# A change to a kernel

A Trainium2 kernel in Tile for eight cores. Each change is traced through the code before it is run; then its result is given, and at the end why.

## The inputs

From the reference program:

~~~python
D_MODEL = 1024
BATCH = 1
SEQ = 512
DEPTH = 2
N_A = DEPTH // 2
N_B = DEPTH - N_A
CONV_W = 3
HEAD_DIM = 64
N_HEADS = D_MODEL // HEAD_DIM
N_KV_HEADS = 4
GROUP = N_HEADS // N_KV_HEADS
WINDOW = 128
BLOCK = 128
ROT_DIM = HEAD_DIM // 4
ROPE_THETA = 500000.0
D_FF = ((8 * D_MODEL // 3 + 255) // 256) * 256
EPS = 1e-6
NEG = -1e30
kernel_name = "yoco_shortconv_swa_sink_hybrid"
_drawn_inputs = setup_float32
def setup_float32(seed: int = 0) -> dict:
    key = jax.random.key(0)
    ks = jax.random.split(key, 24)
    f32 = jnp.float32
    D, F = D_MODEL, D_FF
    QD = N_HEADS * HEAD_DIM
    KVD = N_KV_HEADS * HEAD_DIM
    def nrm(k, shape, fan_in):
        return jax.random.normal(k, shape, f32) * (fan_in ** -0.5)
    def gain(k, shape):
        return 1.0 + 0.05 * jax.random.normal(k, shape, f32)
    return {
        "x": jax.random.normal(ks[0], (BATCH, SEQ, D), f32),
        "a_pre_norm": gain(ks[1], (N_A, D)),
        "a_w_in": nrm(ks[2], (N_A, D, 3 * D), D),
        "a_conv_w": nrm(ks[3], (N_A, CONV_W, D), CONV_W),
        "a_w_out": nrm(ks[4], (N_A, D, D), D),
        "a_post_norm": gain(ks[5], (N_A, D)),
        "ffn_pre_norm": gain(ks[6], (DEPTH, D)),
        "ffn_w_gate_up": nrm(ks[7], (DEPTH, D, 2 * F), D),
        "ffn_w_down": nrm(ks[8], (DEPTH, F, D), F),
        "ffn_post_norm": gain(ks[9], (DEPTH, D)),
        "kv_norm": gain(ks[10], (D,)),
        "w_kv": nrm(ks[11], (D, 2 * KVD), D),
        "b_pre_norm": gain(ks[12], (N_B, D)),
        "b_w_q": nrm(ks[13], (N_B, D, QD), D),
        "b_sinks": 0.5 * jax.random.normal(ks[14], (N_B, N_HEADS), f32),
        "b_w_o": nrm(ks[15], (N_B, QD, D), QD),
        "b_post_norm": gain(ks[16], (N_B, D)),
    }
def setup_float32(seed=0):
    import zlib
    import numpy as np
    out = dict(_drawn_inputs(seed))
    spreads = {}
    factors = {'b_sinks': 5.944}
    for name, (base, spread) in spreads.items():
        noise = np.random.default_rng([zlib.crc32(name.encode()), seed]).standard_normal(out[name].shape)
        drawn = base * np.exp(spread * noise) if base else spread * noise
        out[name] = __import__('jax').numpy.asarray(drawn.astype(out[name].dtype))
    for name, factor in factors.items():
        out[name] = (out[name] * factor).astype(out[name].dtype)
    return out
def setup_inputs():
    return {k: jnp.asarray(v).astype(jnp.bfloat16) for k, v in setup_float32(0).items()}
~~~

## The kernel

This version passes the check below. Parts that the changes do not touch are left out, as marked.

~~~python
import numpy as np
import ml_dtypes
from contextlib import ExitStack
from concourse import mybir, bass
BF = mybir.dt.bfloat16
F32 = mybir.dt.float32
AF = mybir.ActivationFunctionType
OP = mybir.AluOpType
AX = mybir.AxisListType
ALL = ("core_a", "core_b", "hbm")
D = 1024
S = 512
KT = 8
C = 128
NCH = S // C
TP = 16
F = 2816
FS = 352
FP = 384
EPS = 1e-6
WARM = 11
def input_shard_spec():
    return {
        "a_w_out": (None, ALL, None),
        "a_conv_w": (None, None, ALL),
        "ffn_w_down": (None, ALL, None),
        "b_w_q": (None, None, ALL),
        "b_w_o": (None, ALL, None),
        "b_sinks": (None, ALL),
    }
def _tables():
# ... lines 32 to 35 left out
    cs = np.concatenate([np.concatenate([cos, cos]), np.concatenate([sin, sin])], axis=1).astype(np.float32)
# ... lines 37 to 49 left out
    mask = np.zeros((128, 256), np.float32)
# ... lines 51 to 53 left out
    for p in range(128):
        sel[p // 16, p] = 1.0
    selp = (np.arange(128)[:, None] % 16 == np.arange(16)[None, :]).astype(np.float32)
    big = np.concatenate([perm, dup, rdup, sel, selp], axis=1).astype(ml_dtypes.bfloat16)
    ident = np.eye(128, dtype=np.float32).astype(ml_dtypes.bfloat16)
    pp = np.arange(128)
    blk = ((pp[:, None] % 16) == (pp[None, :] % 16)).astype(np.float32) / D
    mask = mask.astype(ml_dtypes.bfloat16)
    return cs, big, mask, ident, blk.astype(np.float32)
PRIO = [
    415, 467, 612, 578, 174, 167, 199, 424, 430, 632, 603, 496, 557, 378, 185, 231, 542, 583, 482, 195, 312, 298, 338,
    295, 345, 511, 490, 372, 488, 296, 562, 260, 494, 282, 615, 251, 343, 359, 287, 414, 362, 140, 431, 572, 351, 354,
    353, 213, 208, 465, 368, 358, 341, 463, 291, 191, 175, 538, 459, 408, 679, 592, 181, 246, 566, 304, 131, 432, 521,
    423, 187, 434, 340, 227, 479, 65, 395, 323, 274, 321, 156, 132, 258, 150, 74, 242, 450, 155, 272, 290, 203, 502,
    391, 534, 305, 124, 348, 445, 126, 335, 80, 180, 107, 158, 147, 327, 120, 277, 173, 273, 35, 401, 326, 357, 169,
    164, 409, 325, 587, 183, 422, 59, 60, 474, 216, 266, 104, 62, 69, 117, 138, 283, 39, 369, 61, 196, 375, 540, 464,
    324, 160, 497, 425, 553, 205, 279, 547, 223, 329, 460, 281, 585, 113, 586, 387, 546, 271, 310, 398, 590, 330, 374,
    253, 297, 300, 591, 303, 193, 85, 524, 286, 376, 620, 443, 379, 248, 394, 451, 436, 564, 611, 200, 404, 483, 444,
    681, 528, 506, 491, 350, 529, 481, 435, 470, 690, 762, 729, 771, 773, 763, 725, 759, 742, 775, 602, 688, 721, 717,
    744, 787, 670, 735, 743, 141, 503, 320, 268, 339, 252, 416, 152, 233, 118, 293, 94, 182, 64, 455, 509, 28, 178,
    316, 265, 238, 500, 115, 284, 264, 294, 262, 292, 129, 259, 495, 319, 377, 186, 249, 288, 437, 236, 816, 826, 819,
    829, 814, 821, 825, 813, 827, 828, 823, 818, 817, 822, 815, 824, 830, 820, 471, 736, 332, 531, 641, 629, 647, 677,
    627, 613, 607, 360, 643, 571, 440, 619, 336, 418, 789, 785, 738, 752, 774, 764, 776, 740, 750, 798, 780, 663, 765,
    727, 746, 791, 734, 745, 796, 716, 739, 778, 708, 650, 519, 747, 703, 702, 640, 730, 569, 713, 753, 701, 687, 692,
    301, 347, 623, 235, 344, 514, 371, 576, 532, 448, 405, 267, 472, 403, 634, 349, 549, 469, 589, 190, 400, 504, 772,
    799, 783, 809, 767, 782, 769, 751, 793, 748, 790, 811, 788, 777, 756, 726, 807, 800, 760, 749, 741, 801, 520, 159,
    656, 541, 513, 453, 551, 516, 441, 365, 608, 442, 454, 537, 660, 635, 278, 462, 367, 618, 600, 579, 526, 580, 458,
    527, 352, 492, 449, 429, 137, 498, 568, 188, 477, 554, 601, 639, 309, 648, 466, 313, 222, 384, 672, 669, 628, 676,
    724, 704, 718, 794, 664, 697, 707, 709, 696, 657, 659, 675, 700, 683, 649, 711, 667, 651, 665, 686, 567, 517, 781,
    685, 617, 419, 652, 473, 624, 565, 630, 485, 229, 212, 254, 128, 179, 103, 439, 373, 121, 49, 29, 315, 151, 399,
    189, 346, 244, 226, 119, 81, 225, 83, 163, 507, 125, 144, 410, 285, 108, 257, 42, 44, 100, 92, 184, 215, 598, 478,
    604, 563, 582, 515, 420, 577, 393, 438, 388, 545, 584, 364, 654, 428, 356, 552, 556, 486, 561, 558, 501, 544, 570,
    499, 621, 599, 723, 363, 480, 382, 555, 530, 484, 536, 58, 73, 122, 192, 51, 70, 26, 22, 82, 36, 130, 134, 84,
    250, 12, 54, 102, 47, 27, 34, 15, 114, 142, 43, 50, 79, 66, 99, 19, 56, 149, 24, 20, 71, 194, 57, 40, 476, 109,
    366, 269, 412, 311, 52, 30, 87, 318, 217, 328, 148, 247, 239, 308, 337, 41, 63, 53, 170, 261, 588, 237, 172, 240,
    533, 67, 21, 333, 210, 48, 23, 106, 95, 230, 218, 299, 493, 559, 275, 380, 157, 457, 489, 593, 145, 221, 389, 390,
    11, 276, 461, 232, 421, 161, 355, 523, 417, 525, 446, 197, 306, 510, 209, 334, 597, 452, 475, 411, 317, 802, 805,
    806, 797, 808, 770, 768, 810, 754, 812, 761, 786, 758, 766, 755, 795, 792, 804, 638, 596, 625, 468, 715, 661, 671,
    505, 560, 574, 653, 447, 710, 508, 633, 609, 645, 594, 680, 678, 575, 662, 626, 712, 605, 693, 668, 644, 728, 674,
    705, 694, 714, 383, 698, 720, 666, 673, 689, 642, 610, 522, 426, 695, 637, 543, 684, 699, 614, 719, 636, 581, 595,
    682, 234, 255, 487, 228, 89, 166, 98, 406, 110, 139, 402, 280, 76, 168, 72, 219, 136, 123, 211, 224, 77, 270, 245,
    37, 68, 127, 46, 112, 289, 256, 97, 220, 101, 135, 154, 105, 75, 25, 86, 55, 78, 116, 38, 45, 177, 96, 241, 153,
    91, 214, 407, 202, 111, 201, 314, 206, 176, 162, 413, 397, 165, 143, 622, 90, 133, 198, 361, 631, 331, 370, 243,
    456, 433, 88, 207, 518, 606, 550, 396, 573, 263, 386, 342, 302, 385, 322, 512, 539, 691, 757, 733, 706, 732, 737,
    784, 731, 722, 6, 9, 33, 8, 4, 7, 14, 17, 2, 13, 3, 1, 10, 16, 0, 32, 5, 18, 307, 171, 427, 146, 616, 392, 381,
    204, 535, 803, 779, 655, 658, 646, 548, 31, 93,
]
class Buf:
    def __init__(self, mk=None, val=None, res=None):
        self.mk, self.val, self.res = mk, val, res
        self.w, self.r = [], []
    def __call__(self):
        if self.val is None:
            self.val = self.mk()
        return self.val
class Op:
    __slots__ = ("eng", "dur", "fn", "deps", "res", "succ", "prio", "start", "end", "lat", "idx", "bias", "acc")
class Sched:
    HOP = 190
    BIAS = 3865
    def __init__(self):
        self.ops, self.cap, self.chunk, self.stage = [], {}, 0, 0
    def res(self, cls, cap):
        self.cap[cls] = cap
        return (cls, object())
    def op(self, eng, dur, fn, r=(), w=(), banks=(), lat=0):
        o = Op()
        o.eng, o.dur, o.fn, o.lat = eng, dur, fn, lat
        o.res = list(dict.fromkeys(b.res for b in [*r, *w, *banks] if b.res is not None))
        o.acc = list(dict.fromkeys(b.res for b in [*r, *w] if b.res is not None and b.res[0] == "bank"))
        o.succ, o.start, o.end, o.idx = [], None, None, len(self.ops)
        o.bias = (self.chunk, self.stage)
        deps = []
        for b in r:
            deps += b.w
        for b in w:
            deps += b.r
        o.deps = list(dict.fromkeys(deps))
        for b in r:
            b.r.append(o)
        for b in w:
            b.w.append(o)
        for d in o.deps:
            d.succ.append(o)
        self.ops.append(o)
        return o
    HOPS = {("PE", "PE"): 60, ("PE", "ACT"): 197, ("PE", "DVE"): 197, ("DVE", "ACT"): 128, ("DVE", "POOL"): 155,
            ("DVE", "PE"): 163, ("ACT", "DVE"): 152, ("ACT", "PE"): 187, ("ACT", "POOL"): 155, ("POOL", "DVE"): 70,
            ("POOL", "Q"): 0, ("Q", "PE"): 0}
    def delay(self, d, o):
        return d.lat + self.HOPS.get((d.eng, o.eng), self.HOP if d.eng != o.eng else 130)
    WIN, DUTY = 3400, 0.8
    def gaps(self, order):
        pe = [o for o in order if o.eng == "PE"]
        span = [(o.start, o.end) for o in pe]
        res = {}
        for a, b in zip(pe, pe[1:]):
            if b.start - a.end < 160 or a.end < 6000:
                continue
            lo, hi = a.end - self.WIN / 2, b.start + self.WIN / 2
            busy = sum(max(0, min(e, hi) - max(s, lo)) for s, e in span) / (hi - lo)
            if busy < self.DUTY:
                n = int((b.start - a.end - 60) * 0.75 / 66)
                if n:
                    res[b] = n
        return res
    def run(self):
        left = {o: len(o.deps) for o in self.ops}
        topo = [o for o in self.ops if not left[o]]
        for o in topo:
            for s in o.succ:
                left[s] -= 1
                if not left[s]:
# ... lines 167 to 229 left out
        return order, max(o.end for o in order)
def kernel(tc, ins, outs):
# ... lines 232 to 240 left out
    with ExitStack() as st:
        W = st.enter_context(tc.sbuf_pool(name="W", bufs=1))
        K = st.enter_context(tc.sbuf_pool(name="K", bufs=1))
        X = st.enter_context(tc.sbuf_pool(name="X", bufs=1))
        T = st.enter_context(tc.sbuf_pool(name="T", bufs=1))
        T3 = st.enter_context(tc.sbuf_pool(name="T3", bufs=1))
        JK = st.enter_context(tc.sbuf_pool(name="JK", bufs=4))
        SM = st.enter_context(tc.sbuf_pool(name="SM", bufs=1))
        PS = st.enter_context(tc.psum_pool(name="PS", bufs=1))
        PF = st.enter_context(tc.psum_pool(name="PF", bufs=1))
        NB = {T: 2, T3: 4, SM: 6}
        def tile(pool, shape, dt, name):
            r = sch.res(name, NB[pool])
            return Buf(lambda: pool.tile(shape, dt, tag=f"{name}{sch.slot[r]}", name=name), res=r)
        def bank(dt=F32):
            n = 512 if dt == F32 else 1024
            r = sch.res("bank", 7)
            return Buf(lambda: PS.tile([128, n], dt, tag=f"bank{sch.slot[r]}", name="bank"), res=r)
        sch = Sched()
        op = sch.op
        def ext(t, b):
            op("EXT%d" % len(sch.ops), t, None, w=[b])
        identt = K.tile([128, 128], BF, name="ident")
        cb = K.tile([128, 528], BF, name="cb")
        blk = K.tile([128, 128], F32, name="blk")
        ident = identt[:]
        perm, dup, rdup = cb[:, 0:128], cb[:, 128:256], cb[:, 256:384]
        sel, selp = cb[0:8, 384:512], cb[:, 512:528]
        mk = K.tile([128, 2, 257], BF, name="mk")
        ctab = K.tile([128, S], F32, name="ctab")
        stab = K.tile([128, S], F32, name="stab")
        xoa = X.tile([128, NCH, 128], BF, name="xoa")
        xo = [xoa[:, c, :] for c in range(NCH)]
        xt0 = X.tile([128, D], BF, name="xt0")
        GN = ["a_pre", "kv", "b_pre", "a_post", "f_pre0", "f_pre1", "f_post0", "f_post1", "b_post"]
        gr = K.tile([8, 9, 128], BF, name="gr")
        cw = K.tile([3, 128], BF, name="cw")
        sk = K.tile([128, 2], BF, name="sk")
        zero = K.tile([128, 1], F32, name="zero")
        warm = K.tile([128, 1], F32, name="warm")
        mhalf = K.tile([128, 1], F32, name="mhalf")
        fill = K.tile([128, 128], BF, name="fill")
        fb = PF.tile([128, 128], F32, name="fb")
# ... lines 284 to 289 left out
        g_apre = K.tile([128, 128], BF, name="g_apre")
        win = W.tile([128, KT, 384], BF, name="win")
        wout = W.tile([128, D], BF, name="wout")
        wgu = [W.tile([128, KT, 2, FP], BF, name=f"wgu{l}") for l in range(2)]
        wdn = [W.tile([128, 3, D], BF, name=f"wdn{l}") for l in range(2)]
# ... lines 295 to 304 left out
        wq = W.tile([128, KT, 128], BF, name="wq")
        wkv = W.tile([128, KT, 128], BF, name="wkv")
        wo = W.tile([128, D], BF, name="wo")
        kvh = pid // 2
        B_xo, B_cw = [Buf() for _ in range(NCH)], Buf()
        B_g0, B_g1, B_g2, B_win, B_wout, B_cb, B_blk, B_sp = (Buf() for _ in range(8))
        B_wi = [Buf() for _ in range(3)]
        B_gu, B_dn = [Buf(), Buf()], [Buf(), Buf()]
        B_id, B_xt0, B_ga, B_mk, B_wk, B_wq, B_tab, B_wo = (Buf() for _ in range(8))
# ... lines 314 to 317 left out
        def load(xfer, w, out_ap, in_fn, win=None):
# ... lines 319 to 324 left out
            def go():
                d = nc.sync.dma_start(out=out_ap, in_=in_fn())
                rec[0] = d
                deps = ([loads[i - win][0].ins.name] if win and i >= win else []) + (anchor[-1:] if win else [])
                for n in deps:
                    tc.add_manual_dep(d.ins, n, mybir.DependencyInfo(mybir.DependencyClass.Sync,
                                                                     mybir.DependencyReason.DATA), reason="pace the loads")
# ... lines 332 to 334 left out
        def load_win(j):
            load(1460, B_wi[j], win[:, :, j * 128:(j + 1) * 128],
                 lambda: ins["a_w_in"][0, :, bass.ds(pid * 128 + j * 1024, 128)].rearrange("(k p) n -> p k n", p=128))
        def grow(i, src, b):
            load(12, b, gr[:, i, :], lambda: src.rearrange("(k p) -> k p", p=128))
        def load_ffn(l, win):
            for k in range(0, KT, 2):
                for j in range(2):
                    load(535, B_gu[l], wgu[l][:, k:k + 2, j, 0:FS],
                         lambda k=k, j=j: ins["ffn_w_gate_up"][l, k * 128:(k + 2) * 128, bass.ds(pid * FS + j * F, FS)]
                         .rearrange("(k p) n -> p k n", p=128), win=win)
            for i in range(3):
                n = 96 if i == 2 else 128
                load(780, B_dn[l], wdn[l][0:n, i, :], lambda i=i, n=n: ins["ffn_w_down"][l, i * 128:i * 128 + n, :], win=win)
        def load_xo(c):
            load(185, B_xo[c], xo[c], lambda: x[0, bass.ds(pid * TP + c * C, TP), :].rearrange("t (k c) -> k t c", k=KT))
# ... lines 351 to 380 left out
        def filler(n):
            for _ in range(n):
                nc.tensor.matmul(fb[:, :], lhsT=fill[:], rhs=fill[:], start=True, stop=True)
        for _ in range(WARM):
            op("PE", 535, lambda: filler(5))
        gcol = K.tile([128, 4, 8], F32, name="gcol")
        grep = K.tile([128, 6, 128], BF, name="grep")
        B_gcol, B_gcol1, B_grep, B_grep1, B_dw = Buf(), Buf(), Buf(), Buf(), Buf()
        dw = K.tile([128, 3, 128], BF, name="dw")
# ... lines 390 to 392 left out
        op("PE", 100, lambda: nc.tensor.matmul(pb()[:, 0:8], lhsT=gr[:, 0, :], rhs=ident[0:8, 0:8], start=True, stop=True),
           r=[B_g0, B_id], w=[pb])
        op("DVE", 70, lambda: nc.vector.tensor_copy(gcol[:, 0, :], pb()[:, 0:8]), r=[pb], w=[B_gcol])
        op("PE", 100, lambda: nc.tensor.matmul(pbc()[:, 0:3], lhsT=cw[:, :], rhs=ident[0:3, 0:3], start=True, stop=True),
           r=[B_cw, B_id], w=[pbc])
        op("DVE", 70, lambda: nc.vector.tensor_copy(gcol[:, 3, 0:3], pbc()[:, 0:3]), r=[pbc], w=[B_gcw])
        op("DVE", 480, lambda: [nc.vector.tensor_scalar(dw[:, i, :], ident, gcol[:, 3, i:i + 1], None, OP.mult)
                                for i in range(3)], r=[B_gcw, B_id], w=[B_dw])
        def f():
            for i in (1, 2):
                nc.tensor.matmul(pb1()[:, i * 8:i * 8 + 8], lhsT=gr[:, i, :], rhs=ident[0:8, 0:8], start=True, stop=True)
        sch.chunk = 3
        op("PE", 200, f, r=[B_g2], w=[pb1])
        op("DVE", 145, lambda: (nc.vector.tensor_copy(gcol[:, 1, :], pb1()[:, 8:16]),
                                nc.vector.tensor_scalar(gcol[:, 2, :], pb1()[:, 16:24], 0.125, None, OP.mult)),
           r=[pb1], w=[B_gcol1])
        sch.chunk = 0
        op("PE", 240, lambda: nc.tensor.matmul(pb2()[:, 0:384], lhsT=sel, rhs=gr[:, 3:6, :], start=True, stop=True),
           r=[B_g1, B_cb], w=[pb2])
        op("PE", 240, lambda: nc.tensor.matmul(pb3()[:, 0:384], lhsT=sel, rhs=gr[:, 6:9, :], start=True, stop=True),
           r=[B_g2, B_cb], w=[pb3])
        op("DVE", 480, lambda: nc.vector.tensor_copy(grep[:, 0:3, :], pb2()[:, 0:384].rearrange("p (i c) -> p i c", i=3)),
           r=[pb2], w=[B_grep])
        op("DVE", 480, lambda: nc.vector.tensor_copy(grep[:, 3:6, :], pb3()[:, 0:384].rearrange("p (i c) -> p i c", i=3)),
           r=[pb3], w=[B_grep1])
        G = {n: grep[:, i, :] for i, n in enumerate(GN[3:])}
        G["a_pre"] = g_apre[:]
        BG = {n: B_grep if i < 3 else B_grep1 for i, n in enumerate(GN[3:])}
        BG["a_pre"] = B_ga
        sch.chunk = 3
        wqg = W.tile([128, KT, 128], BF, name="wqg")
        wkvg = W.tile([128, KT, 128], BF, name="wkvg")
        B_wf, B_sk = Buf(), Buf()
# ... lines 426 to 431 left out
        op("DVE", 70, lambda: nc.vector.tensor_copy(mk[:, :, 256:257], sk[:].unsqueeze(2)), r=[B_mk], w=[B_sk])
        sch.chunk = 0
        h = [K.tile([128, 128], F32, name=f"h_{c}") for c in range(NCH)]
        B_h = [Buf() for _ in range(NCH)]
        cu = X.tile([128, 2 + S], BF, name="cu")
        nc.vector.memset(cu[:, 0:2], 0.0)
        B_cu = [Buf() for _ in range(NCH)]
        QK = [X.tile([128, 2, 128], BF, name=f"QK{c}") for c in range(NCH)]
        vp = [X.tile([128, 64], BF, name=f"vp{c}") for c in range(NCH)]
        B_QK = [Buf() for _ in range(NCH)]
        B_vp = [Buf() for _ in range(NCH)]
        rcv, hT, B_rcv, B_hT = {}, {}, {}, {}
        for c in range(NCH):
            if c:
                hT["x", c] = X.tile([128, KT, 128], BF, name=f"hTx_{c}")
                B_hT["x", c] = [Buf(), Buf()]
            for s_ in range(4):
                rcv[s_, c] = X.tile([128, KT, 128], BF, name=f"rcv{s_}_{c}")
                hT[s_, c] = X.tile([128, D] if s_ == 3 else [128, KT, 128], BF, name=f"hT{s_}_{c}")
                B_rcv[s_, c], B_hT[s_, c] = Buf(), Buf() if s_ == 3 else [Buf(), Buf()]
        shared = [t[:] for t in rcv.values()] + [t[:] for t in hT.values()]
        with tc.collective(replica_groups=[list(range(8))], shared_outs=shared, sems=18 * NCH) as cc:
            semi = iter(cc.sems)
            def a2a(s_, c, src, hf):
                sem = next(semi)
                dst = rcv[s_, c][:, :, hf * 64:(hf + 1) * 64]
                inc = cc.remote_dma_broadcast_einops(dst, src()[:, :, hf * 64:(hf + 1) * 64], remote_sem=sem,
                                                      rearrange="R (u v) S f -> S (R v) u f", sizes={"v": TP})
                cc.wait_inc(sem, inc, acquire=[dst])
            def ag(s_, c, src, hf=0):
                sem = next(semi)
                if s_ == 3:
                    dst = hT[s_, c][:]
                    inc = cc.remote_dma_broadcast_einops(dst, src, remote_sem=sem,
                                                         repeat="R (k t) c -> S (R t) (k c)", sizes={"k": KT})
                else:
                    dst = hT[s_, c][:, :, hf * 64:(hf + 1) * 64]
                    inc = cc.remote_dma_broadcast_einops(dst, src[:, hf * 64:(hf + 1) * 64], remote_sem=sem,
                                                         repeat="R p f -> S p R f")
                cc.wait_inc(sem, inc, acquire=[dst])
            def ag2(s_, c, hx):
                for hf in range(2):
                    xch(lambda hf=hf: ag(s_, c, hx()[:], hf), hx, B_hT[s_, c][hf], 365)
            def split(prev, fn, dur, g0):
                for hf in range(2):
                    yield dur // 2, (lambda hf=hf: fn(range(hf * 4, hf * 4 + 4))), prev[:hf + 1] + g0[:hf], g0[hf]
            def xch(fn, src, dst, xfer=730):
                t = Buf()
                op("POOL", 60, fn, r=[src], w=[t], lat=308)
                op("Q", xfer, None, r=[t], w=[dst], lat=345)
            def hk(s_, c, k):
                return hT[s_, c][:].rearrange("p s (k t) -> p s k t", k=KT)[:, :, k, :]
            def out_proj(s_, c, lhs, rhs, scale, r):
                snd = tile(T3, [128, KT, 128], BF, "snd")
                n = len(lhs)
                half = [Buf(snd, res=snd.res), Buf(snd, res=snd.res)]
                for lo, hi, eng in (((0, 4, "ACT"), (4, 6, "DVE"), (6, 8, "ACT")) if n > 1 else ((0, 4, "DVE"), (4, 8, "ACT"))):
                    b = bank()
                    def mm(g, b=b, lo=lo):
                        for ct in (g, g + 1):
                            for i in range(n):
                                nc.tensor.matmul(b()[:, (ct - lo) * 128:(ct - lo + 1) * 128],
                                                 lhsT=lhs[i](ct), rhs=rhs[i](), start=(i == 0), stop=(i == n - 1))
                    for g in range(lo, hi, 2):
                        op("PE", 66 * 2 * n, lambda g=g, mm=mm: mm(g), r=r, w=[b], banks=[b])
                    def ev(lo=lo, hi=hi, eng=eng, b=b):
                        i = b()[:, 0:(hi - lo) * 128].rearrange("p (c r t) -> p c r t", c=hi - lo, r=8)
                        o = snd()[:].rearrange("p r (c t) -> p c r t", c=8)[:, lo:hi]
                        if eng == "DVE":
                            nc.vector.tensor_scalar(o, i, scale, None, OP.mult)
                        else:
                            nc.scalar.activation(o, i, AF.Copy, scale=scale)
                    w4 = hi - lo == 4
                    op(eng, (598 if w4 else 331) if eng == "DVE" else (478 if w4 else 265), ev, r=[b], w=[half[lo // 4]],
                       banks=[b, snd])
                for hf in range(2):
                    xch(lambda hf=hf: a2a(s_, c, snd, hf), half[hf], B_rcv[s_, c], 365)
            def s0(c):
# ... lines 510 to 512 left out
                def ip(j, ks=range(KT)):
                    b, o = dst[j]
                    for k in ks:
                        nc.tensor.matmul(b()[:, o:o + 128], lhsT=win[:, k, j * 128:(j + 1) * 128],
                                         rhs=hk("x", c, k) if c else xn0[:, k, :], start=(k == 0), stop=(k == KT - 1))
# ... lines 518 to 530 left out
                op("DVE", 200, lambda: nc.vector.tensor_tensor(cu[:, o:o + C], bx()[:, 0:128], bc[1]()[:], OP.mult),
                   r=[bj[2], bc[1]], w=[B_cu[c]])
                y = tile(T, [128, 128], BF, "y")
                bcv = Buf(bx, res=bx.res)
                def conv():
                    for i in range(3):
                        nc.tensor.matmul(bx()[:, 128:256], lhsT=dw[:, i, :], rhs=cu[:, o - 2 + i:o - 2 + i + C],
                                         start=(i == 0), stop=(i == 2))
                op("PE", 66 * 3, conv, r=[B_dw, B_cu[c]] + ([B_cu[c - 1]] if c else []), w=[bcv])
                op("DVE", 200, lambda: nc.vector.tensor_tensor(y()[:], bx()[:, 128:256], bc[0]()[:], OP.mult),
                   r=[bcv, bc[0]], w=[y])
                out_proj(0, c, [lambda ct: wout[:, ct * 128:(ct + 1) * 128]], [lambda: y()[:]], 1.0, [y, B_wout])
            def sqr(src, dst, i=0):
                j = JK.tile([128, 128], BF, name="junk")
                nc.scalar.activation(j[:], src, AF.Square, accum_out=dst()[:, i:i + 1])
            def rs(st_):
                bb = bank()
                op("PE", 120, lambda: nc.tensor.matmul(bb()[:, 0:1], lhsT=blk[:], rhs=st_()[:], start=True, stop=True),
                   r=[st_, B_blk], w=[bb])
                v = tile(SM, [128, 1], F32, "v")
                op("DVE", 65, lambda: nc.vector.tensor_scalar(v()[:], bb()[:, 0:1], EPS, None, OP.add), r=[bb], w=[v])
                rr = tile(SM, [128, 1], F32, "rr")
                op("POOL", 510, lambda: nc.gpsimd.tensor_tensor(rr()[:], v()[:], mhalf[:], OP.pow), r=[v], w=[rr])
                return rr
            def norm_out(s_, c, src, B_src, pre):
                b4 = bank()
                st2 = tile(SM, [128, 1], F32, "st")
                op("ACT", 293, lambda: sqr(src, st2), r=[B_src], w=[st2])
                r2 = rs(st2)
                hs = tile(T3, [128, 128], BF, "hs")
                if pre is not None:
                    op("DVE", 263, lambda: nc.vector.scalar_tensor_tensor(hs()[:], src, r2()[:], G[pre], OP.mult, OP.mult),
                       r=[B_src, r2, BG[pre]], w=[hs])
                else:
                    op("DVE", 196, lambda: nc.vector.tensor_scalar(hs()[:], src, r2()[:], None, OP.mult), r=[B_src, r2],
                       w=[hs])
                op("PE", 66, lambda: nc.tensor.matmul(b4()[:, 0:128], lhsT=hs()[:], rhs=ident, start=True, stop=True),
                   r=[hs], w=[b4])
                hx = tile(T3, [128, 128], BF, "hx")
                op("ACT", 158, lambda: nc.scalar.activation(hx()[:], b4()[:, 0:128], AF.Copy), r=[b4], w=[hx])
                ag2(s_, c, hx)
            xn0 = X.tile([128, KT, 128], BF, name="xn0")
            B_xn0 = Buf()
            def pre_x0():
                sa = tile(SM, [128, 1], F32, "xsa")
                def sqa():
                    j = X.tile([128, D], BF, name="junkx")
                    nc.vector.scalar_tensor_tensor(j[:], xt0[:], 1.0, xt0[:], OP.mult, OP.mult, accum_out=sa()[:])
                op("DVE", 1140, sqa, r=[B_xt0], w=[sa])
                v = tile(SM, [128, 1], F32, "v")
                op("DVE", 70, lambda: nc.vector.tensor_scalar(v()[:], sa()[:], 1.0 / D, EPS, OP.mult, OP.add), r=[sa], w=[v])
                rr = tile(SM, [128, 1], F32, "rr")
                op("POOL", 510, lambda: nc.gpsimd.tensor_tensor(rr()[:], v()[:], mhalf[:], OP.pow), r=[v], w=[rr])
                dg = Buf(lambda: K.tile([128, 128], BF, name="dg"))
                op("DVE", 160, lambda: nc.vector.tensor_scalar(dg()[:], ident, rr()[:], None, OP.mult), r=[rr, B_id], w=[dg])
                for hf in range(2):
                    b = bank()
                    def tr(hf=hf, b=b):
                        for j in range(4):
                            ct = hf * 4 + j
                            nc.tensor.matmul(b()[:, j * 128:(j + 1) * 128], lhsT=xt0[:, ct * 128:(ct + 1) * 128],
                                             rhs=dg()[:], start=True, stop=True)
                    op("PE", 107 * 4, tr, r=[dg, B_xt0], w=[b])
                    if hf == 0:
                        op("DVE", 600, lambda b=b: nc.vector.tensor_tensor(
                            xn0[:, 0:4, :], b()[:, :].rearrange("p (k t) -> p k t", k=4),
                            gcol[:, 0, 0:4].unsqueeze(2).broadcast_to([128, 4, 128]), OP.mult), r=[b, B_gcol], w=[B_xn0])
                    else:
                        op("DVE", 330, lambda b=b: nc.vector.tensor_tensor(
                            xn0[:, 6:8, :], b()[:, 256:512].rearrange("p (k t) -> p k t", k=2),
                            gcol[:, 0, 6:8].unsqueeze(2).broadcast_to([128, 2, 128]), OP.mult), r=[b, B_gcol], w=[B_xn0])
# ... lines 602 to 605 left out
            def pre_x(cs):
                n = len(cs)
                b = bank()
                st_ = tile(SM, [128, 2], F32, "xst")
                for i, c in enumerate(cs):
                    op("ACT", 293, lambda i=i, c=c: sqr(xo[c], st_, i), r=[B_xo[c]], w=[st_])
                bb = Buf(b, res=b.res)
                op("PE", 120, lambda: nc.tensor.matmul(b()[:, 0:n], lhsT=blk[:], rhs=st_()[:, 0:n], start=True, stop=True),
                   r=[st_, B_blk], w=[bb, b])
                v = tile(SM, [128, 2], F32, "xv")
                op("DVE", 70, lambda: nc.vector.tensor_scalar(v()[:, 0:n], b()[:, 0:n], EPS, None, OP.add), r=[bb], w=[v])
                rr = tile(SM, [128, 2], F32, "xrr")
                op("POOL", 510, lambda: nc.gpsimd.tensor_tensor(rr()[:, 0:n], v()[:, 0:n], mhalf[:].broadcast_to([128, n]),
                                                                OP.pow), r=[v], w=[rr])
                for i, c in enumerate(cs):
                    hs = tile(T3, [128, 128], BF, "hs")
                    op("DVE", 263, lambda i=i, c=c, hs=hs: nc.vector.scalar_tensor_tensor(
                        hs()[:], xo[c], rr()[:, i:i + 1], G["a_pre"], OP.mult, OP.mult), r=[B_xo[c], rr, BG["a_pre"]], w=[hs])
                    b4 = bank()
                    op("PE", 66, lambda b4=b4, hs=hs: nc.tensor.matmul(b4()[:, 0:128], lhsT=hs()[:],
                                                                     rhs=ident, start=True, stop=True), r=[hs], w=[b4])
                    hx = tile(T3, [128, 128], BF, "hx")
                    op("ACT", 158, lambda b4=b4, hx=hx: nc.scalar.activation(hx()[:], b4()[:, 0:128], AF.Copy),
                       r=[b4], w=[hx])
                    ag2("x", c, hx)
            def norm(s_, c, post, pre):
                b = bank()
                def sm():
                    for u in range(8):
                        nc.tensor.matmul(b()[:, u * TP:(u + 1) * TP], lhsT=rcv[s_, c][:, u, :], rhs=selp, start=True, stop=True)
                op("PE", 23 * 8, sm, r=[B_rcv[s_, c], B_cb], w=[b], banks=[b])
                st1 = tile(SM, [128, 1], F32, "st")
                op("ACT", 251, lambda: sqr(b()[:, 0:128], st1), r=[b], w=[st1], banks=[b])
                t1 = tile(T3, [128, 128], F32, "t1")
                op("DVE", 200, lambda: nc.vector.tensor_tensor(t1()[:], b()[:, 0:128], G[post], OP.mult), r=[b, BG[post]], w=[t1])
                r1 = rs(st1)
                hold = xo[c] if s_ == 0 else h[c][:]
                if s_ == 3:
                    hb = tile(T3, [128, 128], BF, "hb")
                    op("DVE", 263, lambda: nc.vector.scalar_tensor_tensor(hb()[:], t1()[:], r1()[:], hold, OP.mult, OP.add),
                       r=[t1, r1, B_h[c]], w=[hb])
# ... lines 647 to 649 left out
                op("DVE", 263, lambda: nc.vector.scalar_tensor_tensor(h[c][:], t1()[:], r1()[:], hold, OP.mult, OP.add),
                   r=[t1, r1, B_h[c]] + ([B_xo[c]] if s_ == 0 else []), w=[hn])
# ... lines 652 to 657 left out
                    def gu(m, ks=range(KT), j=j, b=b):
                        for k in ks:
                            nc.tensor.matmul(b()[:, m * 128:(m + 1) * 128], lhsT=wgu[l][:, k, j, m * 128:(m + 1) * 128],
                                             rhs=hk(s_in, c, k), start=(k == 0), stop=(k == KT - 1))
# ... lines 662 to 672 left out
                op("DVE", 470, lambda: nc.vector.scalar_tensor_tensor(u1()[:], th()[:], 1.0, bg()[:, 0:FP], OP.add, OP.mult),
                   r=[th, bg], w=[u1], banks=[bg])
                act = tile(T, [128, 3, 128], BF, "act")
                for lo, hi, bb in ((0, 2, bu01), (2, 3, bu2)):
                    op("DVE", 70 + 133 * (hi - lo), lambda lo=lo, hi=hi: nc.vector.tensor_tensor(
                        act()[:, lo:hi, :], u1()[:, lo * 128:hi * 128].rearrange("p (m t) -> p m t", m=hi - lo),
                        bu()[:, lo * 128:hi * 128].rearrange("p (m t) -> p m t", m=hi - lo), OP.mult),
                       r=[u1, bb], w=[act])
# ... lines 681 to 684 left out
            def attn(c):
                b, g0 = bank(), [Buf(), Buf()]
                for j, w_ in ((1, wkvg), (0, wqg)):
                    def pj(ks=range(KT), j=j, w_=w_):
                        for k in ks:
                            nc.tensor.matmul(b()[:, j * 128:(j + 1) * 128], lhsT=w_[:, k, :], rhs=hk(1, c, k),
                                             start=(k == 0), stop=(k == KT - 1))
# ... lines 692 to 698 left out
                    op("DVE", 335, lambda t_=t_, tab=tab: nc.vector.tensor_tensor(
                        t_()[:], b()[:, 0:256].rearrange("p (j t) -> p j t", j=2),
                        tab[:, c * C:(c + 1) * C].unsqueeze(1).broadcast_to([128, 2, 128]), OP.mult), r=[b, B_tab], w=[t_])
# ... lines 702 to 704 left out
                def rp():
                    for j, m0, m1 in ((0, ident, perm), (1, dup, rdup)):
                        nc.tensor.matmul(b2()[:, j * 128:(j + 1) * 128], lhsT=m0, rhs=ra()[:, j, :], start=True, stop=False)
                        nc.tensor.matmul(b2()[:, j * 128:(j + 1) * 128], lhsT=m1, rhs=rb()[:, j, :], start=False, stop=True)
# ... lines 709 to 718 left out
                sc = [bank(), bank()]
                def msk(j):
                    sl = slice(64 * j, 64 * j + 64)
                    nc.tensor.matmul(sc[j]()[:, k0:257], lhsT=ident, rhs=mk[:, j, k0:257], start=True, stop=False)
                    for z, pos in kbs:
                        nc.tensor.matmul(sc[j]()[:, pos * 128:(pos + 1) * 128], lhsT=QK[c][sl, 0, :], rhs=QK[z][sl, 1, :],
                                         start=False, stop=(z == c))
                for j in range(2):
                    op("PE", 66 * (nk // 64) + 30, lambda j=j: msk(j), r=[B_cb, B_sk, B_mk] + [B_QK[z] for z, _ in kbs], w=[sc[j]])
                nm = tile(SM, [128, 2], F32, "nm")
                p = [tile(T, [128, 257], BF, f"p{j}") for j in range(2)]
                den = tile(SM, [128, 2], F32, "den")
                bt = [bank(BF), bank(BF)]
                pt = [tile(T, [128, 256], BF, f"pt{j}") for j in range(2)]
# ... lines 733 to 741 left out
                    def trp(j=j):
                        for _, pos in kbs:
                            nc.tensor.transpose(bt[j]()[:, pos * 128:(pos + 1) * 128], p[j]()[:, pos * 128:pos * 128 + 128],
                                                ident)
                    op("PE", 66 * nb, trp, r=[p[j]], w=[bt[j]])
                    def ev(j=j):
                        if j == 0:
                            nc.scalar.activation(pt[j]()[:, k0:256], bt[j]()[:, k0:256], AF.Copy)
                        else:
                            nc.vector.tensor_copy(pt[j]()[:, k0:256], bt[j]()[:, k0:256])
# ... lines 752 to 754 left out
                def pv(j):
                    for i, (z, pos) in enumerate(kbs):
                        nc.tensor.matmul(bo()[:, j * 64:(j + 1) * 64], lhsT=pt[j]()[:, pos * 128:(pos + 1) * 128],
                                         rhs=vp[z][:], start=(i == 0), stop=(i == nb - 1))
# ... lines 759 to 770 left out
            def final(c):
                iss = Buf()
                op("SP", 570, lambda: nc.sync.dma_start(out=out[0, c * C:(c + 1) * C, :], in_=hT[3, c][:]),
                   r=[B_hT[3, c]], w=[iss], lat=300)
                op("Q", 780, None, r=[iss])
# ... lines 776 to 806 left out
~~~

## The check

Each version is built for the chip and then run in the instruction-level simulator with its race detector on. The run must end, and the outputs must be finite and agree with the reference within bounds. A version can fail by a data race, a semaphore race, a deadlock, NaN or inf, wrong values, a read of memory that it has not written, or a refusal by the build. The simulator fills memory that was never written with NaN and refuses most reads of bytes that still belong to an earlier tile. Tile gives a tile its slot at its first write; tiles of one tag take their slots in the order in which the code first writes them, while other ready work may be reordered; a deadlock over slots is found when the kernel is built.

## Change 1, to the kernel above

~~~diff
--- before.py
+++ after.py
@@ -59,44 +59,44 @@
     pp = np.arange(128)
     blk = ((pp[:, None] % 16) == (pp[None, :] % 16)).astype(np.float32) / D
     mask = mask.astype(ml_dtypes.bfloat16)
-    return cs, big, mask, ident, blk.astype(np.float32)
+    return cs, big, mask, ident, blk.astype(ml_dtypes.bfloat16)
 PRIO = [
-    415, 467, 612, 578, 174, 167, 199, 424, 430, 632, 603, 496, 557, 378, 185, 231, 542, 583, 482, 195, 312, 298, 338,
-    295, 345, 511, 490, 372, 488, 296, 562, 260, 494, 282, 615, 251, 343, 359, 287, 414, 362, 140, 431, 572, 351, 354,
-    353, 213, 208, 465, 368, 358, 341, 463, 291, 191, 175, 538, 459, 408, 679, 592, 181, 246, 566, 304, 131, 432, 521,
-    423, 187, 434, 340, 227, 479, 65, 395, 323, 274, 321, 156, 132, 258, 150, 74, 242, 450, 155, 272, 290, 203, 502,
-    391, 534, 305, 124, 348, 445, 126, 335, 80, 180, 107, 158, 147, 327, 120, 277, 173, 273, 35, 401, 326, 357, 169,
-    164, 409, 325, 587, 183, 422, 59, 60, 474, 216, 266, 104, 62, 69, 117, 138, 283, 39, 369, 61, 196, 375, 540, 464,
-    324, 160, 497, 425, 553, 205, 279, 547, 223, 329, 460, 281, 585, 113, 586, 387, 546, 271, 310, 398, 590, 330, 374,
-    253, 297, 300, 591, 303, 193, 85, 524, 286, 376, 620, 443, 379, 248, 394, 451, 436, 564, 611, 200, 404, 483, 444,
-    681, 528, 506, 491, 350, 529, 481, 435, 470, 690, 762, 729, 771, 773, 763, 725, 759, 742, 775, 602, 688, 721, 717,
-    744, 787, 670, 735, 743, 141, 503, 320, 268, 339, 252, 416, 152, 233, 118, 293, 94, 182, 64, 455, 509, 28, 178,
-    316, 265, 238, 500, 115, 284, 264, 294, 262, 292, 129, 259, 495, 319, 377, 186, 249, 288, 437, 236, 816, 826, 819,
-    829, 814, 821, 825, 813, 827, 828, 823, 818, 817, 822, 815, 824, 830, 820, 471, 736, 332, 531, 641, 629, 647, 677,
-    627, 613, 607, 360, 643, 571, 440, 619, 336, 418, 789, 785, 738, 752, 774, 764, 776, 740, 750, 798, 780, 663, 765,
-    727, 746, 791, 734, 745, 796, 716, 739, 778, 708, 650, 519, 747, 703, 702, 640, 730, 569, 713, 753, 701, 687, 692,
-    301, 347, 623, 235, 344, 514, 371, 576, 532, 448, 405, 267, 472, 403, 634, 349, 549, 469, 589, 190, 400, 504, 772,
-    799, 783, 809, 767, 782, 769, 751, 793, 748, 790, 811, 788, 777, 756, 726, 807, 800, 760, 749, 741, 801, 520, 159,
-    656, 541, 513, 453, 551, 516, 441, 365, 608, 442, 454, 537, 660, 635, 278, 462, 367, 618, 600, 579, 526, 580, 458,
-    527, 352, 492, 449, 429, 137, 498, 568, 188, 477, 554, 601, 639, 309, 648, 466, 313, 222, 384, 672, 669, 628, 676,
-    724, 704, 718, 794, 664, 697, 707, 709, 696, 657, 659, 675, 700, 683, 649, 711, 667, 651, 665, 686, 567, 517, 781,
-    685, 617, 419, 652, 473, 624, 565, 630, 485, 229, 212, 254, 128, 179, 103, 439, 373, 121, 49, 29, 315, 151, 399,
-    189, 346, 244, 226, 119, 81, 225, 83, 163, 507, 125, 144, 410, 285, 108, 257, 42, 44, 100, 92, 184, 215, 598, 478,
-    604, 563, 582, 515, 420, 577, 393, 438, 388, 545, 584, 364, 654, 428, 356, 552, 556, 486, 561, 558, 501, 544, 570,
-    499, 621, 599, 723, 363, 480, 382, 555, 530, 484, 536, 58, 73, 122, 192, 51, 70, 26, 22, 82, 36, 130, 134, 84,
-    250, 12, 54, 102, 47, 27, 34, 15, 114, 142, 43, 50, 79, 66, 99, 19, 56, 149, 24, 20, 71, 194, 57, 40, 476, 109,
-    366, 269, 412, 311, 52, 30, 87, 318, 217, 328, 148, 247, 239, 308, 337, 41, 63, 53, 170, 261, 588, 237, 172, 240,
-    533, 67, 21, 333, 210, 48, 23, 106, 95, 230, 218, 299, 493, 559, 275, 380, 157, 457, 489, 593, 145, 221, 389, 390,
-    11, 276, 461, 232, 421, 161, 355, 523, 417, 525, 446, 197, 306, 510, 209, 334, 597, 452, 475, 411, 317, 802, 805,
-    806, 797, 808, 770, 768, 810, 754, 812, 761, 786, 758, 766, 755, 795, 792, 804, 638, 596, 625, 468, 715, 661, 671,
-    505, 560, 574, 653, 447, 710, 508, 633, 609, 645, 594, 680, 678, 575, 662, 626, 712, 605, 693, 668, 644, 728, 674,
-    705, 694, 714, 383, 698, 720, 666, 673, 689, 642, 610, 522, 426, 695, 637, 543, 684, 699, 614, 719, 636, 581, 595,
-    682, 234, 255, 487, 228, 89, 166, 98, 406, 110, 139, 402, 280, 76, 168, 72, 219, 136, 123, 211, 224, 77, 270, 245,
-    37, 68, 127, 46, 112, 289, 256, 97, 220, 101, 135, 154, 105, 75, 25, 86, 55, 78, 116, 38, 45, 177, 96, 241, 153,
-    91, 214, 407, 202, 111, 201, 314, 206, 176, 162, 413, 397, 165, 143, 622, 90, 133, 198, 361, 631, 331, 370, 243,
-    456, 433, 88, 207, 518, 606, 550, 396, 573, 263, 386, 342, 302, 385, 322, 512, 539, 691, 757, 733, 706, 732, 737,
-    784, 731, 722, 6, 9, 33, 8, 4, 7, 14, 17, 2, 13, 3, 1, 10, 16, 0, 32, 5, 18, 307, 171, 427, 146, 616, 392, 381,
-    204, 535, 803, 779, 655, 658, 646, 548, 31, 93,
+    514, 626, 461, 531, 748, 828, 820, 470, 804, 802, 693, 703, 446, 784, 577, 684, 615, 735, 406, 666, 434, 701, 538,
+    756, 653, 741, 457, 474, 778, 533, 807, 675, 670, 788, 719, 549, 753, 578, 299, 527, 530, 671, 767, 683, 553, 681,
+    422, 304, 644, 635, 322, 430, 486, 420, 550, 678, 307, 555, 559, 286, 574, 796, 621, 585, 456, 563, 437, 382, 729,
+    587, 257, 572, 483, 292, 464, 494, 688, 231, 465, 613, 600, 506, 524, 393, 787, 260, 659, 148, 227, 614, 668, 343,
+    654, 567, 815, 596, 711, 702, 525, 347, 800, 455, 789, 251, 416, 590, 241, 510, 311, 318, 463, 612, 650, 394, 471,
+    407, 618, 523, 640, 551, 534, 129, 203, 660, 706, 602, 579, 167, 327, 102, 107, 195, 154, 171, 110, 112, 287, 575,
+    790, 628, 720, 508, 687, 722, 769, 775, 583, 798, 568, 410, 814, 588, 581, 715, 806, 570, 622, 261, 554, 397, 781,
+    679, 631, 637, 548, 761, 739, 502, 522, 816, 607, 348, 259, 624, 565, 516, 773, 705, 818, 699, 731, 770, 793, 786,
+    682, 742, 503, 716, 792, 777, 759, 512, 680, 401, 160, 176, 480, 374, 216, 323, 402, 142, 369, 372, 411, 202, 436,
+    338, 694, 356, 172, 328, 545, 334, 412, 473, 199, 390, 441, 497, 220, 319, 281, 191, 460, 158, 123, 264, 245, 310,
+    346, 276, 39, 69, 25, 40, 1, 68, 17, 14, 56, 31, 11, 42, 66, 33, 35, 36, 23, 52, 63, 447, 423, 627, 180, 364, 593,
+    500, 696, 707, 321, 163, 591, 672, 736, 451, 617, 440, 529, 13, 7, 46, 2, 3, 26, 18, 5, 9, 8, 16, 30, 4, 12, 22,
+    21, 6, 0, 685, 750, 413, 478, 655, 399, 766, 636, 757, 404, 586, 368, 665, 605, 809, 309, 625, 569, 147, 284, 335,
+    392, 248, 360, 375, 159, 366, 336, 236, 438, 274, 81, 115, 155, 333, 234, 303, 562, 726, 755, 316, 648, 468, 325,
+    151, 214, 117, 353, 298, 544, 582, 629, 467, 289, 344, 345, 433, 194, 363, 697, 630, 493, 291, 566, 526, 302, 448,
+    561, 661, 427, 419, 751, 384, 511, 592, 371, 435, 452, 252, 342, 279, 118, 373, 265, 177, 134, 237, 93, 161, 130,
+    139, 150, 330, 283, 341, 417, 229, 391, 164, 225, 207, 228, 84, 32, 82, 47, 41, 74, 15, 60, 54, 78, 27, 77, 45,
+    43, 111, 57, 28, 29, 20, 10, 59, 55, 801, 647, 752, 817, 829, 830, 813, 733, 823, 398, 799, 744, 822, 730, 819,
+    646, 811, 821, 395, 695, 476, 246, 421, 196, 388, 378, 258, 528, 359, 771, 352, 580, 409, 362, 208, 389, 80, 19,
+    48, 100, 109, 278, 179, 98, 144, 114, 94, 143, 70, 91, 88, 99, 149, 37, 768, 740, 518, 783, 780, 743, 490, 774,
+    709, 763, 495, 539, 810, 558, 747, 734, 589, 594, 584, 542, 573, 797, 764, 557, 698, 827, 728, 223, 667, 376, 552,
+    718, 488, 492, 826, 738, 808, 776, 475, 604, 700, 779, 732, 704, 481, 639, 367, 662, 692, 458, 772, 658, 235, 714,
+    484, 623, 414, 517, 479, 505, 724, 760, 632, 560, 643, 509, 541, 349, 454, 306, 340, 443, 379, 634, 727, 536, 210,
+    721, 425, 472, 749, 611, 576, 535, 556, 597, 498, 487, 280, 415, 426, 221, 428, 608, 609, 482, 240, 507, 803, 713,
+    385, 676, 651, 606, 691, 405, 758, 439, 519, 198, 271, 188, 521, 326, 717, 745, 723, 301, 386, 657, 477, 540, 794,
+    501, 564, 496, 141, 230, 365, 400, 381, 300, 166, 513, 254, 201, 86, 187, 337, 432, 331, 308, 205, 296, 272, 504,
+    263, 239, 383, 462, 355, 174, 620, 329, 182, 351, 267, 192, 253, 275, 339, 219, 324, 677, 532, 619, 686, 250, 754,
+    641, 418, 782, 489, 645, 450, 190, 320, 601, 642, 520, 795, 616, 737, 712, 825, 663, 547, 543, 690, 387, 537, 674,
+    765, 546, 791, 673, 708, 746, 138, 106, 200, 297, 317, 256, 244, 232, 169, 105, 396, 92, 266, 270, 193, 121, 67,
+    312, 222, 243, 242, 485, 295, 491, 358, 710, 305, 571, 162, 370, 599, 595, 812, 403, 445, 255, 101, 133, 75, 224,
+    137, 157, 185, 206, 96, 128, 215, 226, 83, 170, 125, 238, 269, 186, 122, 51, 249, 124, 377, 466, 116, 204, 189,
+    140, 104, 285, 290, 354, 332, 165, 184, 168, 262, 459, 152, 357, 499, 209, 173, 288, 273, 315, 113, 218, 156, 429,
+    212, 293, 211, 120, 136, 361, 135, 181, 282, 119, 85, 197, 469, 175, 314, 247, 656, 313, 824, 669, 350, 449, 805,
+    762, 649, 610, 785, 652, 603, 515, 380, 638, 598, 431, 633, 444, 277, 725, 178, 213, 132, 217, 87, 294, 108, 131,
+    442, 72, 58, 71, 126, 95, 53, 146, 89, 50, 73, 183, 90, 65, 153, 103, 233, 424, 76, 79, 62, 44, 64, 49, 24, 38,
+    34, 61, 664, 453, 689, 408, 145, 268, 127, 97,
 ]
 class Buf:
     def __init__(self, mk=None, val=None, res=None):
@@ -107,7 +107,7 @@
             self.val = self.mk()
         return self.val
 class Op:
-    __slots__ = ("eng", "dur", "fn", "deps", "res", "succ", "prio", "start", "end", "lat", "idx", "bias", "acc")
+    __slots__ = ("eng", "dur", "fn", "deps", "res", "succ", "prio", "start", "end", "lat", "idx", "bias", "acc", "cols")
 class Sched:
     HOP = 190
     BIAS = 3865
@@ -116,9 +116,10 @@
     def res(self, cls, cap):
         self.cap[cls] = cap
         return (cls, object())
-    def op(self, eng, dur, fn, r=(), w=(), banks=(), lat=0):
+    def op(self, eng, dur, fn, r=(), w=(), banks=(), lat=0, cols=None):
         o = Op()
         o.eng, o.dur, o.fn, o.lat = eng, dur, fn, lat
+        o.cols = dur if cols is None else cols
         o.res = list(dict.fromkeys(b.res for b in [*r, *w, *banks] if b.res is not None))
         o.acc = list(dict.fromkeys(b.res for b in [*r, *w] if b.res is not None and b.res[0] == "bank"))
         o.succ, o.start, o.end, o.idx = [], None, None, len(self.ops)
@@ -137,25 +138,25 @@
             d.succ.append(o)
         self.ops.append(o)
         return o
-    HOPS = {("PE", "PE"): 60, ("PE", "ACT"): 197, ("PE", "DVE"): 197, ("DVE", "ACT"): 128, ("DVE", "POOL"): 155,
+    HOPS = {("PE", "PE"): 0, ("PE", "ACT"): 197, ("PE", "DVE"): 197, ("DVE", "ACT"): 128, ("DVE", "POOL"): 155,
             ("DVE", "PE"): 163, ("ACT", "DVE"): 152, ("ACT", "PE"): 187, ("ACT", "POOL"): 155, ("POOL", "DVE"): 70,
             ("POOL", "Q"): 0, ("Q", "PE"): 0}
     def delay(self, d, o):
         return d.lat + self.HOPS.get((d.eng, o.eng), self.HOP if d.eng != o.eng else 130)
-    WIN, DUTY = 3400, 0.8
+    WIN, DUTY = 3400, 0.7
     def gaps(self, order):
         pe = [o for o in order if o.eng == "PE"]
-        span = [(o.start, o.end) for o in pe]
+        span = [(o.start, o.end, o.cols / o.dur) for o in pe]
         res = {}
         for a, b in zip(pe, pe[1:]):
-            if b.start - a.end < 160 or a.end < 6000:
+            if b.start - a.end < 150 or a.end < 6000:
                 continue
             lo, hi = a.end - self.WIN / 2, b.start + self.WIN / 2
-            busy = sum(max(0, min(e, hi) - max(s, lo)) for s, e in span) / (hi - lo)
-            if busy < self.DUTY:
-                n = int((b.start - a.end - 60) * 0.75 / 66)
-                if n:
-                    res[b] = n
+            busy = sum(max(0, min(e, hi) - max(s, lo)) * f for s, e, f in span) / (hi - lo)
+            n = int((b.start - a.end - 50) * 0.75 / 66)
+            if busy < self.DUTY and n:
+                res[b] = n
+                span.append((a.end, a.end + n * 66, 1.0))
         return res
     def run(self):
         left = {o: len(o.deps) for o in self.ops}
@@ -262,7 +263,7 @@
             op("EXT%d" % len(sch.ops), t, None, w=[b])
         identt = K.tile([128, 128], BF, name="ident")
         cb = K.tile([128, 528], BF, name="cb")
-        blk = K.tile([128, 128], F32, name="blk")
+        blk = K.tile([128, 128], BF, name="blk")
         ident = identt[:]
         perm, dup, rdup = cb[:, 0:128], cb[:, 128:256], cb[:, 256:384]
         sel, selp = cb[0:8, 384:512], cb[:, 512:528]
@@ -545,7 +546,7 @@
                 nc.scalar.activation(j[:], src, AF.Square, accum_out=dst()[:, i:i + 1])
             def rs(st_):
                 bb = bank()
-                op("PE", 120, lambda: nc.tensor.matmul(bb()[:, 0:1], lhsT=blk[:], rhs=st_()[:], start=True, stop=True),
+                op("PE", 27, lambda: nc.tensor.matmul(bb()[:, 0:1], lhsT=blk[:], rhs=st_()[:], start=True, stop=True),
                    r=[st_, B_blk], w=[bb])
                 v = tile(SM, [128, 1], F32, "v")
                 op("DVE", 65, lambda: nc.vector.tensor_scalar(v()[:], bb()[:, 0:1], EPS, None, OP.add), r=[bb], w=[v])
@@ -554,7 +555,7 @@
                 return rr
             def norm_out(s_, c, src, B_src, pre):
                 b4 = bank()
-                st2 = tile(SM, [128, 1], F32, "st")
+                st2 = tile(SM, [128, 1], BF, "st")
                 op("ACT", 293, lambda: sqr(src, st2), r=[B_src], w=[st2])
                 r2 = rs(st2)
                 hs = tile(T3, [128, 128], BF, "hs")
@@ -606,11 +607,11 @@
             def pre_x(cs):
                 n = len(cs)
                 b = bank()
-                st_ = tile(SM, [128, 2], F32, "xst")
+                st_ = tile(SM, [128, 2], BF, "xst")
                 for i, c in enumerate(cs):
                     op("ACT", 293, lambda i=i, c=c: sqr(xo[c], st_, i), r=[B_xo[c]], w=[st_])
                 bb = Buf(b, res=b.res)
-                op("PE", 120, lambda: nc.tensor.matmul(b()[:, 0:n], lhsT=blk[:], rhs=st_()[:, 0:n], start=True, stop=True),
+                op("PE", 27, lambda: nc.tensor.matmul(b()[:, 0:n], lhsT=blk[:], rhs=st_()[:, 0:n], start=True, stop=True),
                    r=[st_, B_blk], w=[bb, b])
                 v = tile(SM, [128, 2], F32, "xv")
                 op("DVE", 70, lambda: nc.vector.tensor_scalar(v()[:, 0:n], b()[:, 0:n], EPS, None, OP.add), r=[bb], w=[v])
@@ -633,8 +634,8 @@
                 def sm():
                     for u in range(8):
                         nc.tensor.matmul(b()[:, u * TP:(u + 1) * TP], lhsT=rcv[s_, c][:, u, :], rhs=selp, start=True, stop=True)
-                op("PE", 23 * 8, sm, r=[B_rcv[s_, c], B_cb], w=[b], banks=[b])
-                st1 = tile(SM, [128, 1], F32, "st")
+                op("PE", 23 * 8, sm, r=[B_rcv[s_, c], B_cb], w=[b], banks=[b], cols=66)
+                st1 = tile(SM, [128, 1], BF, "st")
                 op("ACT", 251, lambda: sqr(b()[:, 0:128], st1), r=[b], w=[st1], banks=[b])
                 t1 = tile(T3, [128, 128], F32, "t1")
                 op("DVE", 200, lambda: nc.vector.tensor_tensor(t1()[:], b()[:, 0:128], G[post], OP.mult), r=[b, BG[post]], w=[t1])
@@ -724,7 +725,8 @@
                         nc.tensor.matmul(sc[j]()[:, pos * 128:(pos + 1) * 128], lhsT=QK[c][sl, 0, :], rhs=QK[z][sl, 1, :],
                                          start=False, stop=(z == c))
                 for j in range(2):
-                    op("PE", 66 * (nk // 64) + 30, lambda j=j: msk(j), r=[B_cb, B_sk, B_mk] + [B_QK[z] for z, _ in kbs], w=[sc[j]])
+                    op("PE", 66 * (nk // 64) + 30, lambda j=j: msk(j), r=[B_cb, B_sk, B_mk] + [B_QK[z] for z, _ in kbs], w=[sc[j]],
+                       cols=50 * (nk // 64))
                 nm = tile(SM, [128, 2], F32, "nm")
                 p = [tile(T, [128, 257], BF, f"p{j}") for j in range(2)]
                 den = tile(SM, [128, 2], F32, "den")
~~~

### Trace

1. The hunks, in order.
 - `_tables` returns `blk` as bfloat16 instead of float32.
 - `PRIO` is replaced; this alters the emission order of ops.
 - `Op` gains the slot `cols`, and `Sched.op` gains the argument `cols=None`.
 - `HOPS` PE to PE goes from 60 to 0. `DUTY` goes from 0.8 to 0.7. `gaps` weights spans by `cols/dur`, uses thresholds 150 and 50, and appends its own filler spans.
 - The SBUF tile `blk` becomes BF, [128,128].
 - The `blk` matmuls in `rs` and `pre_x` get duration 27.
 - `st2` and `st1` (tags `st0..5`) and `xst` become BF.
 - The ops of `sm` and `msk` pass `cols`.

2. `blk` end to end. The table is `(...).astype(np.float32) / D`, so its entries are 0 or 1/1024 = 2^-10, exact in bfloat16. Source and tile change together, to 256 bytes per partition from 512. Does the load become a casting DMA? The load of `B_blk` is in a left-out stretch, so its call cannot be quoted. With both ends bfloat16, a plain copy needs no cast. The Trainium skill's DMA page ties casting to GpSimd, and no cast arises as long as the DRAM constant takes its array's dtype, as the bfloat16 `ident` and `big` from the same return also need.

3. Is any `blk` matmul left with mixed operands? The printed users are `lhsT=blk[:], rhs=st_()[:]` in `rs`, and `rhs=st_()[:, 0:n]` in `pre_x`. Printed callers of `rs` are `norm_out` with `st2` and `norm` with `st1`, both now BF. `pre_x` uses `xst`, now BF. `pre_x0` uses `xsa`, still F32, but that goes to `tensor_scalar(v()[:], sa()[:], 1.0 / D, ...)` and never meets `blk`. Both operands are therefore 2-byte at every printed site, and the output `bb()[:, 0:1]` stays fp32 in PSUM. No mixed pair remains.

4. The tag `st`: `tile(SM, [128, 1], BF, "st")` appears in `norm` and in `norm_out`. Each call makes its own resource of class `st`, capacity 6, and its tag is `st{slot}`. Both sites now ask for the same 2-byte shape, so slots match. `xst` is [128,2] and only `pre_x` asks for it. The change shrinks space, so no sum is needed.

5. The accumulator writes: `nc.scalar.activation(j[:], src, AF.Square, accum_out=dst()[:, i:i + 1])`. The destination is now a 2-byte SBUF element. For `xst` with i=0 it is at byte 0, with i=1 at byte 2, each a multiple of the element size, which is the alignment an SBUF operand needs. The whole-word replacement of narrow writes concerns PSUM, and this is SBUF, so column 1 does not clobber column 0. The matmul reads `0:n` after both ops: it carries `r=[st_]`, and each square carries `w=[st_]`. Every column read is written for n=1 and n=2.

6. Does the builder refuse a bfloat16 accumulator output? The Trainium skill's activation-table page says the accumulator adds fp32 results in the engine, so the sum is rounded once on output. Whether a builder check on low precision covers `accum_out` is not printed; lines 232 to 240, where a permission could be set, are left out. This remains the one open risk.

7. Accuracy. Each partition's sum over 128 columns is rounded to 8 significant bits, relative error at most 2^-9, about 0.2 percent. `blk` adds the eight partials of one token (`pp % 16` equal) in fp32, so the mean square is off by at most 0.2 percent, and `pow` with `mhalf` halves that to 0.1 percent. In `norm_out` and `pre_x` the normalised values go into bfloat16 `hs` anyway, which has the same rounding size. `EPS` is added in fp32 after the matmul. The values stay well inside what bfloat16 activations already carry.

8. `gaps`. The span tuples now have three fields, `(o.start, o.end, o.cols / o.dur)`, the sum unpacks three, and the append pushes three. The outer loop runs over `zip(pe, pe[1:])`, not over `span`, so appending is safe. `o.cols` is set for every op. Printed PE durations are positive: 27, 66, 535, `66 * (nk // 64) + 30`. For the smallest admitted gap, 150, n = int(100*0.75/66) = 1; a zero n is rejected by `and n`. Fillers write only `fb` in its own pool `PF`, reading `fill`. Seven `bank` slots plus `fb` make eight banks. No printed line reads `fb`.

9. `PRIO`. Ids reach 830 in both lists, and the replacement has the same number of rows with ten entries in the last row of each. No op is added or removed, so indices keep their meaning. Could a new order break a dependency? Ops become ready through `deps`; the consuming part of `run` is left out, but slots and durations do not alter these edges.

10. Could the new order interleave two accumulation groups in one bank? `first_mm` clears bits over the whole bank, so a split group would lose its first half. In `attn`, `g0 = [Buf(), Buf()]` is made once before the j loop. `split` has half 0 write `g0[0]` and half 1 read `g0[:1]` and write `g0[1]`. The second j's op reads `g0[1]`, and `for b in r: deps += b.w` puts it after the first j's half 1. The groups cannot interleave there under any priority. `out_proj`, `conv` and `rp` close each group within one op. `gu` and `ip` have left-out callers, so their ordering is not shown.

11. Remote order: `sem = next(semi)` is taken in emission order, and all cores emit the same program, so numbering agrees. `rcv[s_, c]` and `hT[s_, c]` are separate buffers per stage and chunk, and halves use disjoint columns, so an earlier send cannot overwrite a live one. Each `wait_inc` has its own semaphore.

12. Weighing: no certain fault appears. The riskiest new access is the bfloat16 `accum_out` feeding the bfloat16 `blk` matmul; the fp32 internal accumulation, matched dtypes at all three tiles and exact 2^-10 weights close its values. The residual is a builder check on low-precision output (H), then a schedule or deadlock effect of the new order. The forecast is a pass.

Verdict before the run: it passes the check (chance of passing: 77 in 100).

### Result

The version was refused by the build.

~~~text
ValueError: Not accumulating in float32! This might be a precision bug. Fix or silence `with nc.allow_low_precision(reason=...):`
~~~

## Trying a fix

The message refuses an accumulation whose destination is not float32; it gives no line. The printed line that fits is in `sqr`: `accum_out=dst()[:, i:i + 1]`. The change made `st2`, `st1` and `xst` BF, and all three reach it as `dst`, so the squares' sum is written straight into bfloat16. Step 6 left this check open. The other printed `accum_out`, in `pre_x0`, writes `xsa`, which is still F32. This repair keeps BF operands beside the BF `blk`, so it supplies an F32 accumulator output and then a rounded BF copy of it. Doing both inside `sqr` serves all three users, keeps the bfloat16 matmuls, and adds no `op`, so the indices in `PRIO` keep their meaning.

~~~diff
--- before.py
+++ after.py
@@ -544,5 +544,7 @@
             def sqr(src, dst, i=0):
                 j = JK.tile([128, 128], BF, name="junk")
-                nc.scalar.activation(j[:], src, AF.Square, accum_out=dst()[:, i:i + 1])
+                a = JK.tile([128, 1], F32, name="sqacc")
+                nc.scalar.activation(j[:], src, AF.Square, accum_out=a[:])
+                nc.scalar.activation(dst()[:, i:i + 1], a[:], AF.Copy)
             def rs(st_):
                 bb = bank()
~~~

The accumulator output is now F32, and the conversion is an ordinary `AF.Copy` into BF, a form that `hx` already uses. Tile orders the copy after the square. The four `sqacc` slots in `JK` take little space, less than the smaller `blk` frees, and each is released after its copy. The values keep the single rounding of step 7. The remaining risk is a second fault behind the refusal: the left-out load of `blk`, or the new order. Chance of passing: 85 in 100.

The patched version passed the check.

The run confirms that the build accepts an F32 accumulator output followed by an `AF.Copy` into BF, and that the outputs stay within bounds; the patched version was not run on a chip. It cures the fault and keeps the BF tiles and matmuls. If the engine sums in fp32, as step 6 argues, the sum is still rounded once to bfloat16; what changes is that the accumulator output itself is now float32, as the build requires. It gives up one instruction: each `sqr` now holds a second ACT instruction, which the durations 293 and 251 given to `op` do not count. No other printed place needs mending.

## Why change 1 failed

The rule comes from the builder's message: here, the accumulator output of an `nc.scalar.activation` has to be float32 unless low precision was explicitly allowed. The same `accum_out` line stands in the kernel before the change, where F32 tiles protected it. The bfloat16 square output `j` was already accepted there, so it is the accumulator's dtype that decides.

On a chip. The build refuses this version, so no program exists and nothing reaches a chip.

The trace in hindsight. Step 6 went wrong. It reached the right line and asked the right question, "Does the builder refuse a bfloat16 accumulator output?", then answered with what the engine computes and left the builder's own check as a residual risk. Step 12 ranked that risk below a pass. The check counts "a refusal by the build" as a failure, and apart from `blk` the only tiles that the diff moves to `BF` are `accum_out` destinations. The printed `sqr` has no permission around its call, and each printed `accum_out` of the earlier kernel goes to an F32 tile (`st`, `xst` or `xsa`), so nothing printed showed that bfloat16 was admitted.

Step 9 holds: both `PRIO` lists are printed as 36 rows with ten entries in the last, and the diff adds and removes no op, so no index changes meaning. Steps 2, 3 and 7 agree with the pass of the patched version, which still rounds each partial sum once to bfloat16.

To carry over. When a change gives the tile that the `accum_out=` of an `nc.scalar.activation` writes a dtype other than float32, look for an explicit low-precision permission around that instruction, or for a float32 accumulator tile with a separate copy behind it; sound arithmetic in the engine does not satisfy the builder's check.
